# Forming the Strassen-style activation sums in transposed layout at the entry of the up, mix and second up products

A Trainium2 kernel in Tile, reviewed for correctness before it was run.

## The reference

~~~python
import jax, jax.numpy as jnp
from jax import lax
import numpy as np
D_MODEL = 1024
BATCH = 1
SEQ = 1024
DEPTH = 1
HEAD_DIM = 64
HEADS_PER_GROUP = 4
DILATED_GROUPS = ((128, 1), (512, 4), (2048, 16))
N_GROUPS = len(DILATED_GROUPS)
N_ATTN_HEADS = N_GROUPS * HEADS_PER_GROUP
ATTN_WIDTH = N_ATTN_HEADS * HEAD_DIM
ATTN_OUT_WIDTH = HEADS_PER_GROUP * HEAD_DIM
ROT_DIM = HEAD_DIM // 4
ROPE_THETA = 500000.0
BLOCK = 128
POOL_WINDOWS = (2, 4, 8, 16)
POOL_GROUP_WIDTH = 128
POOL_WIDTH = len(POOL_WINDOWS) * POOL_GROUP_WIDTH
N_BRANCHES = 2
IN_WIDTH = 3 * ATTN_WIDTH + POOL_WIDTH + N_BRANCHES * D_MODEL
D_FF = 2816
RMS_EPS = 1e-6
kernel_name = "hybrid_dilated_attn_pool_macaron_block"
def rms_norm(x, g):
    xf = x.astype(jnp.float32)
    y = xf * lax.rsqrt(jnp.mean(xf * xf, axis=-1, keepdims=True) + RMS_EPS)
    return (y * g.astype(jnp.float32)).astype(x.dtype)
def swiglu(x, w1, w3, w2):
    return (jax.nn.silu(x @ w1) * (x @ w3)) @ w2
def rope_tables(seq):
    pos = jnp.arange(seq, dtype=jnp.float32)
    inv = ROPE_THETA ** (-jnp.arange(0, ROT_DIM, 2, dtype=jnp.float32) / ROT_DIM)
    ang = pos[:, None] * inv[None, :]
    return jnp.cos(ang), jnp.sin(ang)
def apply_partial_rope(x, cos, sin):
    xf = x.astype(jnp.float32)
    half = ROT_DIM // 2
    x1, x2 = xf[..., :half], xf[..., half:ROT_DIM]
    c, s = cos[None, :, None, :], sin[None, :, None, :]
    out = jnp.concatenate([x1 * c - x2 * s, x2 * c + x1 * s, xf[..., ROT_DIM:]], axis=-1)
    return out.astype(x.dtype)
def dilated_window_attention(q, k, v, window, dilation):
    B, S, H, Dh = q.shape
    r = dilation
    L = S // r
    n_back = window // r
    nb = -(-L // BLOCK)
    Lp = nb * BLOCK
    def to_blocks(t):
        t = t.reshape(B, L, r, H, Dh).transpose(0, 2, 1, 3, 4)
        t = jnp.pad(t, ((0, 0), (0, 0), (0, Lp - L), (0, 0), (0, 0)))
        return t.reshape(B, r, nb, BLOCK, H, Dh)
    def band(t):
        prev = jnp.pad(t[:, :, :-1], ((0, 0), (0, 0), (1, 0), (0, 0), (0, 0), (0, 0)))
        return jnp.concatenate([prev, t], axis=3)
    qb = to_blocks(q)
    kk = band(to_blocks(k))
    vv = band(to_blocks(v))
    s = jnp.einsum('brnqhd,brnkhd->brnhqk', qb, kk).astype(jnp.float32) * (Dh ** -0.5)
    qi = jnp.arange(BLOCK)[:, None]
    kj = jnp.arange(2 * BLOCK)[None, :]
    dist = qi + BLOCK - kj
    key_pos = (jnp.arange(nb)[:, None, None] - 1) * BLOCK + kj[None]
    allowed = (dist >= 0)[None] & (dist <= n_back)[None] & (key_pos >= 0)
    s = jnp.where(allowed[None, None, :, None], s, -jnp.inf)
    m = jnp.max(s, axis=-1, keepdims=True)
    p = jnp.exp(s - m)
    l = jnp.sum(p, axis=-1, keepdims=True)
    o = jnp.einsum('brnhqk,brnkhd->brnqhd', p, vv.astype(jnp.float32)) / jnp.swapaxes(l, 3, 4)
    lse = (m + jnp.log(l))[..., 0]
    o = o.reshape(B, r, Lp, H, Dh)[:, :, :L].transpose(0, 2, 1, 3, 4).reshape(B, S, H, Dh)
    lse = lse.transpose(0, 1, 2, 4, 3).reshape(B, r, Lp, H)[:, :, :L].transpose(0, 2, 1, 3).reshape(B, S, H)
    return o, lse
def dilated_mixture_attention(q, k, v):
    B, S = q.shape[:2]
    cos, sin = rope_tables(S)
    q = apply_partial_rope(q, cos, sin)
    k = apply_partial_rope(k, cos, sin)
    outs, lses = [], []
    for g, (window, dilation) in enumerate(DILATED_GROUPS):
        hs = slice(g * HEADS_PER_GROUP, (g + 1) * HEADS_PER_GROUP)
        o, lse = dilated_window_attention(q[:, :, hs], k[:, :, hs], v[:, :, hs], window, dilation)
        outs.append(o)
        lses.append(lse)
    alpha = jax.nn.softmax(jnp.stack(lses, axis=0), axis=0)
    o = jnp.sum(alpha[..., None] * jnp.stack(outs, axis=0), axis=0)
    return o.reshape(B, S, ATTN_OUT_WIDTH).astype(v.dtype)
def multiscale_pool(p, w_pool, pool_scale):
    B, S, C = p.shape
    pf = p.astype(jnp.float32)
    cs0 = jnp.concatenate([jnp.zeros((B, 1, C), jnp.float32), jnp.cumsum(pf, axis=1)], axis=1)
    outs = []
    for gi, win in enumerate(POOL_WINDOWS):
        cs = slice(gi * POOL_GROUP_WIDTH, (gi + 1) * POOL_GROUP_WIDTH)
        c = cs0[..., cs]
        lagged = jnp.pad(c[:, :S - win + 1], ((0, 0), (win - 1, 0), (0, 0)))
        cnt = jnp.minimum(jnp.arange(1, S + 1), win).astype(jnp.float32)[None, :, None]
        outs.append((c[:, 1:] - lagged) / cnt - pf[..., cs])
    d = jnp.stack(outs, axis=2).astype(p.dtype)
    y = jnp.einsum('bsgc,gcd->bsgd', d, w_pool).reshape(B, S, C)
    return y * pool_scale
def setup_inputs(seed: int = 0) -> dict:
    key = jax.random.key(seed)
    ks = jax.random.split(key, 20)
    f32 = jnp.float32
    def nrm(k, shape, fan_in):
        return jax.random.normal(k, shape, f32) * (fan_in ** -0.5)
    def gain(k, shape):
        return 1.0 + 0.02 * jax.random.normal(k, shape, f32)
    L = DEPTH
    return {
        "x": jax.random.normal(ks[0], (BATCH, SEQ, D_MODEL), f32),
        "ffn1_norm": gain(ks[1], (L, D_MODEL)),
        "ffn1_w1": nrm(ks[2], (L, D_MODEL, D_FF), D_MODEL),
        "ffn1_w3": nrm(ks[3], (L, D_MODEL, D_FF), D_MODEL),
        "ffn1_w2": nrm(ks[4], (L, D_FF, D_MODEL), D_FF),
        "mix_norm": gain(ks[5], (L, D_MODEL)),
        "w_in": nrm(ks[6], (L, D_MODEL, IN_WIDTH), D_MODEL),
        "w_branch_attn": nrm(ks[7], (L, ATTN_OUT_WIDTH, D_MODEL), ATTN_OUT_WIDTH),
        "w_branch_pool": nrm(ks[8], (L, POOL_WIDTH, D_MODEL), POOL_WIDTH),
        "pool_w": nrm(ks[9], (L, len(POOL_WINDOWS), POOL_GROUP_WIDTH, POOL_GROUP_WIDTH), POOL_GROUP_WIDTH),
        "pool_scale": gain(ks[10], (L, POOL_WIDTH)),
        "w_out": nrm(ks[11], (L, D_MODEL, D_MODEL), D_MODEL),
        "ffn2_norm": gain(ks[12], (L, D_MODEL)),
        "ffn2_w1": nrm(ks[13], (L, D_MODEL, D_FF), D_MODEL),
        "ffn2_w3": nrm(ks[14], (L, D_MODEL, D_FF), D_MODEL),
        "ffn2_w2": nrm(ks[15], (L, D_FF, D_MODEL), D_FF),
        "final_norm": gain(ks[16], (D_MODEL,)),
    }
def reference(x, ffn1_norm, ffn1_w1, ffn1_w3, ffn1_w2, mix_norm, w_in, w_branch_attn, w_branch_pool,
              pool_w, pool_scale, w_out, ffn2_norm, ffn2_w1, ffn2_w3, ffn2_w2, final_norm):
    B, S, D = x.shape
    h = x
    for l in range(DEPTH):
        h = h + 0.5 * swiglu(rms_norm(h, ffn1_norm[l]), ffn1_w1[l], ffn1_w3[l], ffn1_w2[l])
        u = rms_norm(h, mix_norm[l])
        proj = u @ w_in[l]
        o = 0
        q = proj[..., o:o + ATTN_WIDTH].reshape(B, S, N_ATTN_HEADS, HEAD_DIM); o += ATTN_WIDTH
        k = proj[..., o:o + ATTN_WIDTH].reshape(B, S, N_ATTN_HEADS, HEAD_DIM); o += ATTN_WIDTH
        v = proj[..., o:o + ATTN_WIDTH].reshape(B, S, N_ATTN_HEADS, HEAD_DIM); o += ATTN_WIDTH
        pz = proj[..., o:o + POOL_WIDTH]; o += POOL_WIDTH
        gates = jax.nn.sigmoid(proj[..., o:o + N_BRANCHES * D_MODEL].reshape(B, S, N_BRANCHES, D_MODEL))
        y_attn = dilated_mixture_attention(q, k, v) @ w_branch_attn[l]
        y_pool = multiscale_pool(pz, pool_w[l], pool_scale[l]) @ w_branch_pool[l]
        merged = gates[:, :, 0] * y_attn + gates[:, :, 1] * y_pool
        h = h + merged @ w_out[l]
        h = h + 0.5 * swiglu(rms_norm(h, ffn2_norm[l]), ffn2_w1[l], ffn2_w3[l], ffn2_w2[l])
    return rms_norm(h, final_norm)
_drawn_inputs = setup_inputs
def setup_inputs(seed=0):
    import zlib
    import numpy as np
    out = dict(_drawn_inputs(seed))
    spreads = {}
    factors = {'ffn1_norm': 6.117,
     'mix_norm': 5.766,
     'pool_scale': 17.093,
     'ffn2_norm': 24.269,
     'final_norm': 8.19}
    for name, (base, spread) in spreads.items():
        noise = np.random.default_rng([zlib.crc32(name.encode()), seed]).standard_normal(out[name].shape)
        drawn = base * np.exp(spread * noise) if base else spread * noise
        out[name] = __import__('jax').numpy.asarray(drawn.astype(out[name].dtype))
    for name, factor in factors.items():
        out[name] = (out[name] * factor).astype(out[name].dtype)
    return out
~~~

## The kernel before

This version passed the check below.

Parts that the change does not touch are left out, as marked.

~~~python
import math
from contextlib import ExitStack
import numpy as np
import concourse.bass as bass
import concourse.tile as tile
from concourse import mybir
from concourse._compat import with_exitstack
F32 = mybir.dt.float32
F32R = mybir.dt.float32r
AF = mybir.ActivationFunctionType
OP = mybir.AluOpType
AX = mybir.AxisListType
P = 128
S = 1024
D = 1024
NT = S // P
KT = D // P
DFF = 2816
NFT = DFF // P
EPS = 1e-6
HALF = 512
HD = 64
SC = HD ** -0.5
GROUPS = 3
HPAIRS = 2
POOL_WINDOWS = (2, 4, 8, 16)
NEG = -1.0e30
RAW_BUFS = 7
TMP_BUFS = 3
# ... lines 30 to 36 left out
class Stream:
    def __init__(self, nc, pool):
        self.nc, self.pool = nc, pool
        self.pieces, self.tiles = [], {}
        self.depth = self.n_loaded = self.n_used = self.n_back = self.end = 0
    def load(self):
        while self.n_loaded < min(self.end, self.n_back + self.depth):
            j = self.n_loaded
            src, shape, *place = self.pieces[j]
            t = self.pool.tile([P, 1024], F32, tag="raw", bufs=RAW_BUFS, name=f"raw{j}") if not place else place[0](f"raw{j}")
# ... lines 47 to 65 left out
NPAIR = NFT // 2
PAIRS = [slice(j, min(j + 2, NPAIR)) for j in range(0, NPAIR, 2)]
class Product:
    def __init__(self, left, right, loads, drops, to):
        self.left, self.right, self.loads, self.drops, self.to = left, right, loads, drops, to
DOWN = [
# ... lines 72 to 79 left out
MIX = []
# ... lines 81 to 85 left out
AHEAD = 4
# ... lines 87 to 119 left out
):
    nc = tc.nc
    ve, ac, gp, pe = nc.vector, nc.scalar, nc.gpsimd, nc.tensor
    def sbuf(name, side="left", bufs=1):
        return tc.tile_pool(name=name, bufs=bufs, side=side, reuse_waits="tile")
# ... lines 125 to 127 left out
    psum = ctx.enter_context(tc.tile_pool(name="psum", bufs=4, space=bass.MemoryType.PSUM))
    dram = ctx.enter_context(tc.tile_pool(name="dram", bufs=1, space=bass.MemoryType.DRAM))
    def bank(tag, name):
        return psum.tile([P, HALF], F32, tag=tag, name=name)
    def tmp(name):
        return keep.tile([P, 1024], F32, tag="tmp", bufs=TMP_BUFS, name=name)
    def row(name):
        return keep.tile([P, 1024], F32, tag="raw", bufs=RAW_BUFS, name=name)
    def h_tile(name):
        return keep.tile([P, D], F32, tag="h", bufs=NT, name=name)
    consts.tile([P, 24], F32, name="pad")
    ident = consts.tile([P, P], F32, name="ident")
    ones = consts.tile([P, P], F32, name="ones")
    mhalf = consts.tile([P, 1], F32, name="mhalf")
    consts.tile([P, 32], F32, name="pad2")
# ... lines 143 to 145 left out
    h_dram = [[dram.tile([P, D], F32, name=f"h{i}_dram{t}") for t in range(NT)] for i in range(2)]
    def load_gain(src, name):
        t = keep.tile([P, D], F32, tag="gain", bufs=1, name=f"gain_{name}")
# ... lines 149 to 176 left out
    LATE = [([(pool_w, (512,))], None, 512)] + [([(w_ab[d], (768,))], None, 768) for d in range(KT)]
# ... lines 178 to 183 left out
    late_w = [dram.tile([P, 2, late[2]], F32, name=f"late_w{i}") for i, late in enumerate(LATE)]
# ... lines 185 to 194 left out
    def squares(t, out):
        inv[t] = small.tile([P, 2], F32, tag="nst", name=f"nst_{t}")
        ac.activation(out, h[t], AF.Square, accum_out=inv[t][:, 0:1])
    def inverse(t):
        st = inv[t]
        ve.tensor_scalar(st[:, 0:1], st[:, 0:1], 1.0 / D, EPS, op0=OP.mult, op1=OP.add)
        gp.tensor_tensor(st[:, 1:2], st[:, 0:1], mhalf, op=OP.pow)
    def scaled(t, out, gain):
        ve.scalar_tensor_tensor(out, h[t], inv.pop(t)[:, 1:2], gain, op0=OP.mult, op1=OP.mult)
# ... lines 204 to 211 left out
    SUMS = ("t4", "b22", "b11", "t2", "b21", "t3", "t1")
    LOWS, HIGHS = slice(0, HALF), slice(HALF, S)
    def sums_of_x(pool, name, order, **kw):
        return {
            s: tuple(pool.tile([P, 4, HALF], F32R, name=f"x{part}_{s}_{name}", **kw) for part in ("hi", "lo"))
            for s in order
        }
    class Sevens:
        def __init__(self, name, X, fw, fs=None):
            self.name, self.X, self.fw, self.fs = name, X, fw, fs or fw
            self.n_lo = 0
        def half_tile(self, tag, n):
            return self.fs.tile([P, HALF], F32, tag=tag, bufs=4, name=f"{tag}_{self.name}{n}")
        def split(self, src, n, eng=None):
            w = self.fw.tile([P, 2, HALF], F32R, tag="wc", bufs=4, name=f"wc_{self.name}{n}")
            ac.activation(w[:, 0], src, AF.Copy)
            self.n_lo += 1
            eng = eng or (ve if self.n_lo % 3 == 0 else gp)
            eng.tensor_tensor(w[:, 1], src, w[:, 0].bitcast(F32), op=OP.subtract)
            return w
        def product(self, p, w, x, start=True):
            hi, lo = self.X[x]
            for k in range(4):
                r = slice(k * P, (k + 1) * P)
                for q, (a, b) in enumerate(three((w[:, 0, r], w[:, 1, r]), (hi[:, k, :], lo[:, k, :]))):
                    pe.matmul(p, a, b, start=(start and k == 0 and q == 0), stop=(k == 3 and q == 2),
                              skip_group_check=not start)
    ORDER = (1, 6, 2, 7, 5, 4, 3)
    class Quad:
        def __init__(self, sv, n):
            self.sv, self.n = sv, n
            self.a = []
            self.bank, self.w = {}, {}
        def get(self):
            r = raws.get()
            self.a += [r[:, :HALF], r[:, HALF:]]
        def operand(self, m, eng=None):
            if not self.a or (m not in (1, 2) and len(self.a) == 2):
                self.get()
            a11, a12 = self.a[:2]
            a21, a22 = self.a[2:] or (None, None)
            n, half_tile = self.n, self.sv.half_tile
            if m == 1:
                src = a11
# ... lines 256 to 259 left out
            elif m == 6:
                self.s1 = half_tile("s", f"{n}1")
                ve.tensor_tensor(self.s1, a21, a22, op=OP.add)
                self.s2 = half_tile("s", f"{n}2")
                ve.tensor_tensor(self.s2, self.s1, a11, op=OP.subtract)
                src = self.s2
            elif m == 7:
                src = half_tile("s", f"{n}3")
                ve.tensor_tensor(src, a11, a21, op=OP.subtract)
            elif m == 5:
                src = self.s1
            else:
                src = half_tile("s", f"{n}4")
                ve.tensor_tensor(src, a12, self.s2, op=OP.subtract)
            self.w[m] = self.sv.split(src, f"{n}{m}", eng)
        def run(self, m, back=True):
            if m not in self.w:
                self.operand(m)
            w, n = self.w.pop(m), self.n
            x = {1: "b11", 2: "b21", 3: "b22", 4: "t4", 5: "t1", 6: "t2", 7: "t3"}[m]
            key = {1: "x", 2: "x", 5: "v", 3: "v"}.get(m, m)
            if m not in (2, 3):
                self.bank[key] = bank("mm" if key in ("x", "v") else "acc", f"u_{self.sv.name}{n}{m}")
            self.sv.product(self.bank[key], w, x, start=m not in (2, 3))
            if m == 3 and back:
                raws.back(2)
            return self.bank[key]
    class Rows:
        def __init__(self, X, what, src, t, tag="acc"):
            q = t % 4
            self.hi, self.lo = (v[:, :, q * P:(q + 1) * P] for v in X[what])
            p = bank(tag, f"x_{what}_{t}")
            self.p = p.rearrange("p (k q) -> p k q", k=4)
            for k in range(4):
                pe.transpose(self.p[:, k, :], src[:, k * P:(k + 1) * P], ident)
            ac.activation(self.hi, self.p, AF.Copy)
        def lower(self):
            ve.tensor_tensor(self.lo, self.p, self.hi.bitcast(F32), op=OP.subtract)
    class Entry:
        def __init__(self, sv, todo, low, more):
            self.sv, self.todo, self.low, self.more = sv, todo, low, more
            self.banks = {}
        def operand(self, i):
            if i < len(self.todo):
                self.todo[i][0].operand(self.todo[i][1], gp)
        def out(self, i):
            self.todo[i][2](self.todo[i][1], self.banks.pop(i))
        def product(self, i):
            self.banks[i] = self.todo[i][0].run(self.todo[i][1])
        def run(self, high, after, first=0):
            X = self.sv.X
            y = high(4, 1)
            for t in range(4, NT):
                i = first + 2 * (t - 4)
                k = i + 1
                self.product(i)
                if t + 1 < NT:
                    high(t + 1, 0)
                lo = self.low[t - 4]
                b11, b21, b12, b22 = lo[:, LOWS], lo[:, HIGHS], y[:, LOWS], y[:, HIGHS]
                s = Rows(X, "b22", b22, t)
                t1, t3 = b11, b21
                t2, t4 = (self.sv.half_tile("s", f"{n}_{t}") for n in ("t2", "t4"))
                ve.tensor_tensor(t1, b12, b11, op=OP.subtract)
                ve.tensor_tensor(t2, b22, t1, op=OP.subtract)
                ve.tensor_tensor(t4, t2, b21, op=OP.subtract)
                gp.tensor_tensor(t3, b22, b12, op=OP.subtract)
                s.lower()
                self.operand(i + 2)
                self.out(i)
                self.product(k)
                self.operand(k + 2)
                rs = [Rows(X, what, src, t) for what, src in (("t1", t1), ("t2", t2), ("t4", t4), ("t3", t3))]
                if t + 1 < NT:
                    y = high(t + 1, 1)
                for r in rs:
                    r.lower()
                self.out(k)
                after(t)
                if t >= NT - 2:
                    self.more(t - NT + 2)
    class Pair:
        def __init__(self, sv, j, sums, early=False, spare=False):
            self.sv, self.j, self.sums = sv, j, sums
            self.place_of = [h_tile if spare else tmp, h_tile if early else tmp]
            self.u2 = (lambda n: h_tile(f"u2_{n}")[:, :HALF]) if spare else (lambda n: sv.half_tile("u", n))
            self.y = []
            self.A, self.B = Quad(sv, f"{j}a"), Quad(sv, f"{j}b")
            self.u = {}
        def place(self, row, cols):
            while len(self.y) <= row:
                self.y.append(self.place_of[len(self.y)](f"y_{self.sv.name}{self.j}_{len(self.y)}"))
            return self.y[row][:, cols]
        def a(self, m):
# ... lines 354 to 356 left out
        def a_out(self, m, p):
            lows, highs = slice(0, HALF), slice(HALF, S)
            u2 = self.place(0, highs)
            if m == 1:
                ac.activation(u2, p, AF.Copy)
            elif m == 6:
                ve.tensor_tensor(u2, p, u2, op=OP.add)
            elif m == 2:
                ac.activation(self.place(0, lows), p, AF.Silu)
            elif m == 7:
                ve.tensor_tensor(self.place(1, lows), p, u2, op=OP.add)
            elif m == 5:
                c22 = self.place(1, highs)
                ve.tensor_tensor(c22, p, self.place(1, lows), op=OP.add)
                ac.activation(c22, c22, AF.Silu)
            elif m == 4:
                u3 = self.place(1, lows)
                ve.scalar_tensor_tensor(u3, p, -1.0, u3, op0=OP.mult, op1=OP.add)
                ac.activation(u3, u3, AF.Silu)
            else:
                ve.tensor_tensor(u2, p, u2, op=OP.add)
                ac.activation(u2, u2, AF.Silu)
        def b_out(self, m, p):
            lows, highs = slice(0, HALF), slice(HALF, S)
            u, j = self.u, self.j
            if m == 1:
                u[2] = self.u2(f"{j}2")
                ac.activation(u[2], p, AF.Copy)
            elif m == 6:
                ve.tensor_tensor(u[2], p, u[2], op=OP.add)
# ... lines 387 to 389 left out
            elif m == 7:
                u[3] = self.sv.half_tile("u", f"{j}3")
                ve.tensor_tensor(u[3], p, u[2], op=OP.add)
            elif m == 5:
                c = self.sv.half_tile("u", f"{j}4")
                ve.tensor_tensor(c, p, u[3], op=OP.add)
                d = self.place(1, highs)
# ... lines 397 to 408 left out
        def parts(self, place=None):
            j, y = self.j, self.y
            lows, highs = slice(0, HALF), slice(HALF, S)
            a11, a21, a12, a22 = (y[0][:, lows], y[0][:, highs], y[1][:, lows], y[1][:, highs])
            def spill(m, src):
                nc.sync.dma_start(self.sums[m][j // 2][:, j % 2, :], src)
            both = (place or row)(f"gb_{self.sv.name}{j}")
            spill(2, a11)
            spill(3, a22)
# ... lines 418 to 420 left out
            yield
            ve.tensor_tensor(a21, a21, a11, op=OP.subtract)
            ve.tensor_tensor(a12, a12, a22, op=OP.subtract)
            spill(6, a12)
            spill(5, a21)
            e = both[:, lows] if place else self.sv.half_tile("u", f"{j}5")
            ve.tensor_tensor(e, a11, a22, op=OP.add)
            spill(0, e)
    def up(sv, sums, between, name, room, begun):
        with tc.manual_schedule():
            last = ORDER[-1]
# ... lines 432 to 495 left out
    def spilled(name):
        return [
            [dram.tile([P, js.stop - js.start, HALF], F32, name=f"gs_{name}{m}_{js.start}") for js in PAIRS]
            for m in range(7)
        ]
    class Down:
        def __init__(self, name, sums, half_tile, pair):
            self.name, self.sums, self.half_tile = name, sums, half_tile
            self.parts = pair.parts(self.place)
# ... lines 505 to 511 left out
        def place(self, name):
            return self.dp.tile([P, 1024], F32, tag="sum", bufs=1, name=name)
        def load(self, i, alloc=None):
            alloc = alloc or (tmp if i > 3 else lambda n: self.dp.tile([P, 1024], F32, tag="g", bufs=2, name=n))
# ... lines 516 to 519 left out
        def split(self, side, srcs, n):
            hi, lo = (
                self.dp.tile([P, 2, HALF], F32R, tag=f"{side}{part}", bufs=3, name=f"{side}{part}_{self.name}{n}")
# ... lines 523 to 575 left out
        def run(self, pool, after, tick=None):
            def half_tile(tag, n):
                return pool.tile([P, HALF], F32, tag=tag, bufs=4, name=f"{tag}_{self.name}{n}")
# ... lines 579 to 609 left out
    gain1 = consts.tile([P, KT], F32, name="gain1")
    warm = consts.tile([P, 1], F32, name="warm")
    cnt = consts.tile([P, 4, 16], F32, name="cnt")
    psc = consts.tile([P, 4], F32, name="psc")
    nc.scalar.dma_start(gain1, ffn1_norm)
    ac.activation(warm, mhalf, AF.Silu)
    scope = ExitStack()
    X = sums_of_x(scope.enter_context(sbuf("x1")), "f1", SUMS)
# ... lines 618 to 622 left out
    gain_row = keep.tile([P, D], F32, tag="gain", bufs=1, name="gain_ffn1")
# ... lines 624 to 626 left out
    def load_all():
        nc.scalar.dma_start(ident, c_ident)
        load_rows(0, 1, 2, 3)
        raws.depth = 2
# ... lines 631 to 639 left out
        raws.load()
    def pre_run(sv, todo, first, low):
        return Entry(sv, [(*((q.A, m, q.a_out), (q.B, m, q.b_out))[k],) for q, m in todo for k in range(2)], low,
                     lambda n: first.A.operand((6, 7)[n]))
    def begin_up1():
        load_all()
        idle = bank("mm", "idle")
        def keep_on(n):
            for _ in range(n):
                pe.matmul(idle[:, :P], ones, ones, start=True, stop=True)
        def widen(b):
            k = slice(4 * b, 4 * b + 4)
            ve.tensor_copy(columns[:, k], gain1[:, k, None].to_broadcast([P, 4, P]))
        def gains(b):
            p = bank("acc", f"gain{b}")
            for k in range(4):
                pe.transpose(p[:, k * P:(k + 1) * P], columns[:, 4 * b + k], ident)
            return p
        r = {}
        def rows(t, what, c):
            scaled_part(t, c, gain_row)
            r[t] = Rows(X, what, h[t][:, c], t)
        keep_on(12)
        widen(0)
# ... lines 664 to 667 left out
        keep_on(2)
        ve.tensor_copy(gain_row[:, LOWS], g[0])
        squares(1, square)
        squares(2, square)
        rows(0, "b11", LOWS)
        inverse(1)
        keep_on(2)
        inverse(2)
        squares(3, square)
        rows(1, "b11", LOWS)
        r[0].lower()
        keep_on(3)
        rows(2, "b11", LOWS)
        inverse(3)
        r[1].lower()
        keep_on(3)
        pairs = [Pair(sv1, j, sums, True, j == 2) for j in range(3)]
        entry = pre_run(sv1, [(q, m) for m in (1, 2) for q in pairs[:2]] + [(pairs[2], m) for m in (1, 2)],
                        pairs[0], h[:4])
        entry.operand(0)
        rows(3, "b11", LOWS)
        r[2].lower()
        keep_on(2)
        r[3].lower()
        ve.tensor_copy(gain_row[:, HIGHS], g[1])
        entry.product(0)
        entry.operand(1)
        square2 = columns_tile
        squares(4, square2)
        for t in (0, 1):
            rows(t, "b21", HIGHS)
        entry.product(1)
        entry.out(0)
        entry.operand(2)
        entry.operand(3)
        inverse(4)
        r[0].lower()
        for t in (2, 3):
            rows(t, "b21", HIGHS)
            r[t - 1].lower()
        entry.product(2)
        entry.out(1)
        squares(5, square2)
        r[3].lower()
        entry.product(3)
        entry.operand(4)
        entry.out(2)
        entry.operand(5)
        entry.out(3)
        def high(t, part):
            if part == 0:
                inverse(t)
                return
            scaled(t, h[t], gain_row)
            return h[t]
        def after(t):
            if t + 2 < NT:
                squares(t + 2, square2)
            if t == 5:
                raws.depth = 8
# ... lines 728 to 735 left out
    def room1():
        scope.close()
        X_mix.update(sums_of_x(mstack.enter_context(sbuf("xa")), "mix", ("b21", "b11")))
        return down_room("f1")
    def load_residual():
# ... lines 741 to 754 left out
    qk_dram = [dram.tile([2, 2, HD, S], F32, name=f"qk{u}") for u in range(HPAIRS * GROUPS)]
    rot_dram = [[dram.tile([2, 2, 2, 16, HALF], F32, name=f"rot{u}_{n}") for n in range(2)]
                for u in range(HPAIRS * GROUPS)]
    table_dram = [dram.tile([P, 2, HALF], F32, name=f"table{g}") for g in range(GROUPS)]
    v_dram = [dram.tile([P, 2, S], F32, name=f"v{u}") for u in range(HPAIRS * GROUPS)]
    pool_dram = [dram.tile([P, 2, S], F32, name=f"pool{g}") for g in range(4)]
    gate_dram = [dram.tile([P, 2, S], F32, name=f"gate{d}") for d in range(KT)]
# ... lines 762 to 773 left out
    class Mix:
        def __init__(self, sv, q):
            self.kind, self.g, self.hp = MIX[q]
            self.q = q
            self.quad = Quad(sv, f"m{q}")
            self.order = self.g if self.kind in ("qk", "v") else 0
            self.y, self.then = [], None
        def place(self, row_, half):
            while len(self.y) <= row_:
                n = f"y_m{self.q}_{len(self.y)}"
                early = self.q < 2 and not self.y
                self.y.append(fm.tile([P, S], F32, tag="y", bufs=2, name=n) if early else h_tile(n))
            return by_tiles(self.order, self.y[row_], half)
        def out(self, m, p):
            p = from_bank(self.order, p)
            gate = self.kind == "gate"
            if m == 1:
                ac.activation(self.place(0, 1), p, AF.Copy)
            elif m == 6:
                u2 = self.place(0, 1)
                ve.tensor_tensor(u2, p, u2, op=OP.add)
            elif m == 2:
                ac.activation(self.place(0, 0), p, AF.Sigmoid if gate else AF.Copy)
            elif m == 7:
                ve.tensor_tensor(self.place(1, 0), p, self.place(0, 1), op=OP.add)
# ... lines 799 to 845 left out
        def turn(self):
            yield 1
            for hp in range(HPAIRS):
                u = hp * GROUPS + self.g
                parts = [keep.tile([P, S], F32R, tag="h", bufs=NT, name=f"v{u}_{part}") for part in range(2)]
# ... lines 851 to 862 left out
        def window(self):
            yield 1
            for a in range(2):
# ... lines 866 to 877 left out
                st = small.tile([P, 16], F32, tag="pst", name=f"pst{g}")
# ... lines 879 to 903 left out
    def load_pool_w():
        pool_w_in.append(fm.tile([P, 2, HALF], F32R, tag="y", bufs=2, name="pool_w"))
        nc.sync.dma_start(pool_w_in[0].bitcast(F32), late_w[0])
    tables = {}
    def load_table(g):
        tables[g] = keep.tile([P, 2, HALF], F32, tag="gain", bufs=1, name=f"table{g}_in")
        nc.sync.dma_start(tables[g], table_dram[g])
    def split_late(i):
# ... lines 912 to 916 left out
        if op is None:
            hi = keep.tile([P, 1024], F32R, tag="tmp", bufs=TMP_BUFS, name=f"late_hi{i}")[:, :n]
        else:
            hi = flat[1].bitcast(F32R)
            for c in (LOWS, HIGHS):
                ve.tensor_tensor(w[:, c], w[:, c], flat[1][:, c], op=op)
                yield 1
        lo = w.bitcast(F32R)
        for c in range(0, n, HALF):
            c = slice(c, min(c + HALF, n))
            ac.activation(hi[:, c], w[:, c], AF.Copy)
            gp.tensor_tensor(lo[:, c], w[:, c], hi[:, c].bitcast(F32), op=OP.subtract)
            yield 1
        yield 1
# ... lines 931 to 944 left out
    def split_ring(u, n):
        hi, lo, y = ring[u][n // 2]
        c = (LOWS, HIGHS)[n % 2]
        ac.activation(hi[:, c], y[:, c], AF.Copy)
        gp.tensor_tensor(lo[:, c], y[:, c], hi[:, c].bitcast(F32), op=OP.subtract)
    def first_ring():
        load_ring(0, lambda dt, n: keep.tile([P, S], dt, tag="h", bufs=NT, name=n))
# ... lines 952 to 955 left out
    def part_tile(name):
        return keep.tile([P, S], F32R, tag="h", bufs=NT, name=name)
    def row_part(name):
        return keep.tile([P, S], F32R, tag="raw", bufs=RAW_BUFS, name=name)
# ... lines 960 to 975 left out
    def mix_operand(k):
        if k < len(items):
            q, m = items[k]
            if q == len(mixes):
                mixes.append(Mix(svm, q))
            mixes[q].quad.operand(m, None if k > 1 else gp)
    entry = Entry(svm, [(q.quad, m, q.out) for j in (0, 2) for m in (1, 2) for q in mixes[j:j + 2]], h[:4],
                  mix_operand)
    with sbuf("steps1", "right") as pool:
        rows_y = {}
        def own_row(n):
            return pool.tile([P, D], F32, tag="row", bufs=3, name=n)
# ... lines 988 to 991 left out
        def widen(g):
            wide[g] = own_row(f"wide{g}").rearrange("p (s j t a c) -> p s j t a c", s=2, j=4, t=2, a=4)
            for s in range(2):
                for t in range(2):
                    src = given[0][:, g * NT + 4 * t:g * NT + 4 * t + 4, None, 16 * s:16 * s + 16]
                    gp.tensor_copy(wide[g][:, s, :, t], src.to_broadcast([P, 4, 4, 16]))
        def make_table(g, tag):
            tab = own_row(f"table{g}").rearrange("p (s c) -> p s c", s=2)
            for s in range(2):
                p = bank(tag, f"table{g}_{s}")
                for j in range(4):
                    pe.transpose(p[:, j * P:(j + 1) * P], wide[g][:, s, j].rearrange("p t a c -> p (t a c)"),
                                 ident)
                ac.activation(tab[:, s, :], p, AF.Copy)
            nc.scalar.dma_start(table_dram[g], tab)
        def rows_first(t, tag):
            rs = [Rows(X_mix, "b11", h[t][:, LOWS], t, tag), Rows(X_mix, "b21", h[t][:, HIGHS], t, tag)]
            for r in rs:
                r.lower()
        def after1(m, t):
            if m == len(DOWN) - 3:
                nc.sync.dma_start(h_dram[0][t], h[t])
                squares(t, own_row(f"square{t}"))
            elif m == len(DOWN) - 1:
                nc.sync.dma_start(h_dram[0][4 + t], h[4 + t])
                if t < 3:
                    rows_y[4 + t] = tmp(f"hn_mix{4 + t}")
                    squares(4 + t, rows_y[4 + t])
                if 0 < t < 3:
                    inverse(3 + t)
        def scale_in_place(t):
            scaled(t, h[t], gains_of[0])
        tasks = {
            4: [(load_rope,), (load_small,)],
            9: [(widen, 0)],
            10: [(make_table, 0, "mm")],
            15: [(widen, 1)],
            16: [(make_table, 1, "acc")],
            21: [(widen, 2)],
            22: [(make_table, 2, "mm")],
# ... lines 1032 to 1035 left out
            35: [(scale_in_place, 3), (rows_first, 2, "mm")],
            37: [(rows_first, 3, "acc")],
            39: [(entry.operand, 0), (entry.operand, 1)],
        }
# ... lines 1040 to 1045 left out
    dstack.close()
    X_mix.update(sums_of_x(mstack.enter_context(sbuf("xb")), "mix", ("b22", "t2", "t3", "t1", "t4")))
    def high_mix(t, part):
        if part == 0:
# ... lines 1050 to 1058 left out
    with tc.manual_schedule():
# ... lines 1060 to 1062 left out
        for k in range(len(items) + 4):
# ... lines 1064 to 1086 left out
            if k == 7 * 12:
                tables.clear()
                mask = keep.tile([P, 384], F32, tag="gain", bufs=1, name="mask")
# ... lines 1090 to 1099 left out
    y_pool = [left_b.enter_context(sbuf(f"pool{g}")).tile([P, 2, S], F32R, name=f"pool_in{g}") for g in range(4)]
# ... lines 1101 to 1108 left out
    def w_o_tile(i):
        w_o_parts[i] = wo_pools[i // 2 % 2].tile([P, 2, 2, HALF], F32R, tag="wo", bufs=2, name=f"w_o{i}")
# ... lines 1111 to 1133 left out
    def load_whole(i):
        w_o_in[i] = load_block(DOWN[i // 2].right[0], i % 2, row, f"w_o_in{i}")
    def split_whole(i, eng):
        w, src = w_o_tile(i), w_o_in.pop(i)
        ac.activation(w[:, 0], src, AF.Copy)
# ... lines 1139 to 1144 left out
    N = len(slots)
    uses = [hp * GROUPS + g for hp, g, i in slots if i == 0]
    def ring_tile(dt, name):
        return rings.tile([P, S], dt, tag="ring", bufs=8, name=name)
    stats = [att_small.tile([P, GROUPS, NT, 4], F32, name=f"stats{hp}") for hp in range(HPAIRS)]
    own_stats = {}
    st_dram = [[dram.tile([S, 4], F32, name=f"st{hp}_{g}") for g in range(GROUPS)] for hp in range(HPAIRS)]
# ... lines 1152 to 1165 left out
    def make_factors(hp, eng):
        st = stats[hp]
        m, l = st[:, :, :, 0:2], st[:, :, :, 2:4]
        top = att_small.tile([P, 1, NT, 2], F32, name=f"top{hp}")
        w = att_small.tile([P, GROUPS, NT, 2], F32, name=f"w{hp}")
        f = att_small.tile([P, GROUPS, NT, 2], F32, name=f"f{hp}")
# ... lines 1172 to 1183 left out
        f_of[hp] = sums_o.tile([P, GROUPS, NT * 2, HD], F32, tag="f", bufs=1, name=f"f_of{hp}")
# ... lines 1185 to 1202 left out
    T = {}
# ... lines 1204 to 1215 left out
    def masked(s):
# ... lines 1217 to 1223 left out
        else:
            if i == 0:
                own_stats[hp, g] = att_small.tile([P, NT, 4], F32, name=f"own_stats{hp}_{g}")
            st = own_stats[hp, g][:, i, :]
        e = ep.tile([P, 4 * P], F32, tag="e", bufs=4, name=f"e{s}")
# ... lines 1229 to 1258 left out
    def split_p(q):
        tiles, n = pair(q)
        hi = a2.tile([P, 2 * HALF], F32R, tag="ehi", name=f"ehi{q}")
        lo = a2.tile([P, 2 * HALF], F32R, tag="elo", name=f"elo{q}")
# ... lines 1263 to 1289 left out
    def gather(s):
# ... lines 1291 to 1294 left out
        if i == 0:
            own[hp, g] = sums_o.tile([P, S], F32, tag="o", bufs=HPAIRS * GROUPS, name=f"o{hp}_{g}")
# ... lines 1297 to 1299 left out
    att_parts = {}
    def combine(hp, half, adds, lower):
        c = (LOWS, HIGHS)[half]
        o = [own[hp, g][:, c] for g in range(GROUPS)]
# ... lines 1304 to 1314 left out
    by_pool = [dram.tile([P, S], F32, name=f"by_pool{d}") for d in range(KT)]
# ... lines 1316 to 1360 left out
    MERGE_AHEAD = 5
    EVENS, ODDS = range(0, KT, 2), range(1, KT, 2)
# ... lines 1363 to 1371 left out
    def merge(k):
# ... lines 1373 to 1385 left out
        if (half, d % 2) not in merged:
            merged[half, d % 2] = late["merged"].tile([P, 4, HALF], F32, name=f"merged{half}_{d % 2}")
# ... lines 1388 to 1501 left out
    LEFT = {
        0: ((0, 0), (1, 1), OP.add), 1: ((1, 0), (1, 1), OP.add), 2: ((0, 0),), 3: ((1, 1),),
        4: ((0, 0), (0, 1), OP.add), 5: ((1, 0), (0, 0), OP.subtract), 6: ((0, 1), (1, 1), OP.subtract),
    }
    STEPS = 2 * len(DOWN)
    ops, banks = {}, {}
    def scratch(n):
        return op.tile([P, D], F32, tag="sum", bufs=2, name=n)
    lefts = {}
    def sum_o(i):
# ... lines 1512 to 1515 left out
        if len(srcs) > 1:
            lefts[i] = scratch(f"o_sum{i}").rearrange("p (a c) -> p a c", a=2)
            for q in range(2):
                gp.tensor_tensor(lefts[i][:, q], srcs[0][:, q], srcs[1][:, q], op=left[2])
    def hi_o(i):
        ops[i] = tuple(op.tile([P, 2, HALF], F32R, tag=f"a{part}", bufs=3, name=f"o_{part}{i}") for part in ("hi", "lo"))
        ac.activation(ops[i][0], lefts[i], AF.Copy)
    def lo_o(i):
        hi, lo = ops[i]
        ve.tensor_tensor(lo, lefts.pop(i), hi.bitcast(F32), op=OP.subtract)
    def split_o(i):
        hi_o(i)
        lo_o(i)
    def multiply_o(i, t):
        m, st = divmod(i, 2)
        if m not in banks:
            banks[m] = [bank(("acc", "mm")[m % 2], f"wo{m}_{q}") for q in range(4)]
        w, ts = w_o_parts[i], slice(t * P, (t + 1) * P)
        for j in range(2):
            for q, (l, r) in enumerate(three(tuple(v[:, j, ts] for v in ops[i]), tuple(w[:, v, j] for v in range(2)))):
                pe.matmul(banks[m][t], l, r, start=(st == 0 and j == 0 and q == 0), stop=(st == 1 and j == 1 and q == 2))
    def add_o(m, t):
        for (th, n), sign in DOWN[m].to:
            hs = h[4 * th + t][:, n * HALF:(n + 1) * HALF]
            if sign > 0:
                ve.tensor_tensor(hs, banks[m][t], hs, op=OP.add)
            else:
                ve.scalar_tensor_tensor(hs, banks[m][t], -1.0, hs, op0=OP.mult, op1=OP.add)
    def step_o(i, ts=range(4)):
        for t in ts:
            multiply_o(i, t)
        if 3 in ts and (i + 3) // 2 in (2, 3, 4, 6) and i + 3 < STEPS:
            load_w_o(i + 3)
    def adds_o(m, ts):
        for t in ts:
            add_o(m, t)
    def rows_first2(t):
        return [Rows(X2, "b11", h[t][:, LOWS], t), Rows(X2, "b21", h[t][:, HIGHS], t)]
    def scaled2(t):
        scaled(t, h[t] if t < 4 else rows_y[t], gain2)
    def lower(rs):
        for r in rs:
            r.lower()
    with tc.manual_schedule():
        for k in range(6):
            merge(k)
            if k == 3:
                sum_o(0)
                sum_o(1)
                split_o(0)
            if k > 1:
                reload(k - 2)
        split_o(1)
        step_o(0)
        sum_o(2)
        for k in range(6, 11):
            merge(k)
            if k in (7, 9):
                load_whole(2 + (k - 7) // 2)
# ... lines 1575 to 1584 left out
        for t in range(4, NT):
            reload(t)
        X2.update(sums_of_x(late["xa"], "f2", ("b21", "b11")))
        for i in range(2, STEPS - 4):
            step_o(i)
# ... lines 1590 to 1606 left out
        inverse(1)
        scaled2(0)
        hi_o(STEPS - 1)
        inverse(2)
        scaled2(1)
        inverse(3)
        scaled2(2)
        scaled2(3)
        lo_o(STEPS - 1)
        step_o(STEPS - 4)
        raws.end = len(raws.pieces)
        raws.depth = 4
        raws.load()
        r = [rows_first2(t) for t in range(2)]
        step_o(STEPS - 3, range(2))
        lower(r[0])
        lower(r[1])
        r.append(rows_first2(2))
        step_o(STEPS - 3, range(2, 4))
        lower(r[2])
        r.append(rows_first2(3))
        adds_o(m - 1, range(2))
        lower(r[3])
        adds_o(m - 1, range(2, 4))
        entry2.operand(0)
        entry2.operand(1)
        for t in range(4):
            for i in (STEPS - 2, STEPS - 1):
                multiply_o(i, t)
            add_o(m, t)
            nc.sync.dma_start(h_dram[1][4 + t], h[4 + t])
            if t < 3:
                rows_y[4 + t] = tmp(f"hn_f2_{4 + t}")
                squares(4 + t, rows_y[4 + t])
            if t > 0:
                inverse(3 + t)
            if t == 2:
                scaled2(4)
        wo.close()
        m1.close()
        sv2.fs = fs.enter_context(sbuf("fs2", "right"))
        X2.update(sums_of_x(x2.enter_context(sbuf("x2b")), "f2", ("t2", "t3", "t1", "t4", "b22")))
        raws.depth = 5
        raws.load()
# ... lines 1651 to 1674 left out
    def own_row(n):
        return pool.tile([P, D], F32, tag="row", bufs=2, name=n)
    def after2(m, t):
        if m != len(DOWN) - 3 and m != len(DOWN) - 1:
            return
        if m == len(DOWN) - 1:
            t += 4
        rows = slice(t * P, (t + 1) * P)
        if t < NT - 1:
            nc.sync.dma_start(out[rows, :], norm_rows(t, final_gain, "n4", own_row if t < 4 else row))
            return
        y = row("hn_last")
        st = small.tile([P, 4], F32, tag="nlast", name="nst_last")
        for j in range(2):
            c = slice(j * HALF, (j + 1) * HALF)
            ac.activation(y[:, c], h[t][:, c], AF.Square, accum_out=st[:, j:j + 1])
        ve.tensor_scalar(st[:, 0:1], st[:, 0:1], 1.0 / D, EPS, op0=OP.mult, op1=OP.add)
        ve.scalar_tensor_tensor(st[:, 2:3], st[:, 1:2], 1.0 / D, st[:, 0:1], op0=OP.mult, op1=OP.add)
        gp.tensor_tensor(st[:, 3:4], st[:, 2:3], mhalf, op=OP.pow)
        for j in range(2):
            c = slice(j * HALF, (j + 1) * HALF)
            ve.scalar_tensor_tensor(y[:, c], h[t][:, c], st[:, 3:4], final_gain[:, c],
                                    op0=OP.mult, op1=OP.mult)
# ... lines 1698 to 1703 left out
def _constants():
    f = np.float32
    ident = np.eye(P, dtype=f)
    q, k = np.arange(P)[:, None], np.arange(P)[None, :]
    mask = np.zeros((P, 384), f)
# ... lines 1709 to 1758 left out
_ORDER = [
# ... lines 1760 to 1763 left out
def kernel(**inputs):
# ... lines 1765 to 1769 left out
    for name in _ORDER:
        v = np.ascontiguousarray(given[name])
        arrays[f"in_{name}_dram"] = v
        args.append(nc.dram_tensor(f"in_{name}_dram", v.shape, mybir.dt.from_np(v.dtype), kind="ExternalInput").ap())
    args.append(nc.dram_tensor("out_0_dram", (S, D), F32, kind="ExternalOutput").ap())
# ... lines 1775 to 1779 left out
~~~

## The change

The entry of each seven-product block needs the activations and their sums t1 to t4 in transposed form. Instead of forming the sums in row layout and transposing each one, the new code transposes only the four quarters b11, b21, b12 and b22 and does the additions on the transposed data. The transposed b11 and b21 are copied from PSUM back over the matching halves of `h[t]` by `Rows.keep`. A new `Parts` class splits the SBUF sums into high and low parts without using the tensor engine. This removes three of the five transpose groups per token tile in `Entry.run`.

~~~diff
--- before.py
+++ after.py
@@ -287,15 +287,25 @@
     class Rows:
         def __init__(self, X, what, src, t, tag="acc"):
             q = t % 4
             self.hi, self.lo = (v[:, :, q * P:(q + 1) * P] for v in X[what])
-            p = bank(tag, f"x_{what}_{t}")
+            p = self.flat = bank(tag, f"x_{what}_{t}")
             self.p = p.rearrange("p (k q) -> p k q", k=4)
             for k in range(4):
                 pe.transpose(self.p[:, k, :], src[:, k * P:(k + 1) * P], ident)
             ac.activation(self.hi, self.p, AF.Copy)
         def lower(self):
             ve.tensor_tensor(self.lo, self.p, self.hi.bitcast(F32), op=OP.subtract)
+        def keep(self, dst):
+            ac.activation(dst.rearrange("p (k q) -> p k q", k=4), self.p, AF.Copy)
+    class Parts:
+        def __init__(self, X, what, src, t, eng):
+            q, self.eng = t % 4, eng
+            self.hi, self.lo = (v[:, :, q * P:(q + 1) * P] for v in X[what])
+            self.src = src.rearrange("p (k q) -> p k q", k=4)
+            ac.activation(self.hi, self.src, AF.Copy)
+        def lower(self):
+            self.eng.tensor_tensor(self.lo, self.src, self.hi.bitcast(F32), op=OP.subtract)
     class Entry:
         def __init__(self, sv, todo, low, more):
             self.sv, self.todo, self.low, self.more = sv, todo, low, more
             self.banks = {}
@@ -314,25 +324,29 @@
                 k = i + 1
                 self.product(i)
                 if t + 1 < NT:
                     high(t + 1, 0)
-                lo = self.low[t - 4]
-                b11, b21, b12, b22 = lo[:, LOWS], lo[:, HIGHS], y[:, LOWS], y[:, HIGHS]
-                s = Rows(X, "b22", b22, t)
-                t1, t3 = b11, b21
-                t2, t4 = (self.sv.half_tile("s", f"{n}_{t}") for n in ("t2", "t4"))
-                ve.tensor_tensor(t1, b12, b11, op=OP.subtract)
-                ve.tensor_tensor(t2, b22, t1, op=OP.subtract)
-                ve.tensor_tensor(t4, t2, b21, op=OP.subtract)
-                gp.tensor_tensor(t3, b22, b12, op=OP.subtract)
-                s.lower()
+                b11, b21 = (self.low[t - 4][:, c] for c in (LOWS, HIGHS))
+                p12 = bank("acc", f"x_b12_{t}")
+                for j in range(4):
+                    c = slice(j * P, (j + 1) * P)
+                    pe.transpose(p12[:, c], y[:, c], ident)
+                s = Rows(X, "b22", y[:, HIGHS], t)
+                t1, t2 = (self.sv.half_tile("s", f"{n}_{t}") for n in ("t1", "t2"))
+                ve.tensor_tensor(t1, p12, b11, op=OP.subtract)
+                ve.tensor_tensor(t2, s.flat, t1, op=OP.subtract)
+                rs = [Parts(X, "t2", t2, t, ve)]
+                gp.tensor_tensor(b11, t2, b11, op=OP.subtract)
+                ve.tensor_tensor(b21, t2, b21, op=OP.subtract)
+                rs[0].lower()
                 self.operand(i + 2)
                 self.out(i)
                 self.product(k)
                 self.operand(k + 2)
-                rs = [Rows(X, what, src, t) for what, src in (("t1", t1), ("t2", t2), ("t4", t4), ("t3", t3))]
                 if t + 1 < NT:
                     y = high(t + 1, 1)
+                s.lower()
+                rs = [Parts(X, what, src, t, eng) for what, src, eng in (("t1", t1, ve), ("t4", b21, ve), ("t3", b11, gp))]
                 for r in rs:
                     r.lower()
                 self.out(k)
                 after(t)
@@ -691,8 +705,10 @@
         r[3].lower()
         ve.tensor_copy(gain_row[:, HIGHS], g[1])
         entry.product(0)
         entry.operand(1)
+        for t in range(4):
+            r[t].keep(h[t][:, LOWS])
         square2 = columns_tile
         squares(4, square2)
         for t in (0, 1):
             rows(t, "b21", HIGHS)
@@ -708,8 +724,10 @@
         entry.product(2)
         entry.out(1)
         squares(5, square2)
         r[3].lower()
+        for t in range(4):
+            r[t].keep(h[t][:, HIGHS])
         entry.product(3)
         entry.operand(4)
         entry.out(2)
         entry.operand(5)
@@ -1007,8 +1025,10 @@
         def rows_first(t, tag):
             rs = [Rows(X_mix, "b11", h[t][:, LOWS], t, tag), Rows(X_mix, "b21", h[t][:, HIGHS], t, tag)]
             for r in rs:
                 r.lower()
+            for r, c in zip(rs, (LOWS, HIGHS)):
+                r.keep(h[t][:, c])
         def after1(m, t):
             if m == len(DOWN) - 3:
                 nc.sync.dma_start(h_dram[0][t], h[t])
                 squares(t, own_row(f"square{t}"))
@@ -1552,11 +1572,13 @@
     def rows_first2(t):
         return [Rows(X2, "b11", h[t][:, LOWS], t), Rows(X2, "b21", h[t][:, HIGHS], t)]
     def scaled2(t):
         scaled(t, h[t] if t < 4 else rows_y[t], gain2)
-    def lower(rs):
+    def lower(t, rs):
         for r in rs:
             r.lower()
+        for r, c in zip(rs, (LOWS, HIGHS)):
+            r.keep(h[t][:, c])
     with tc.manual_schedule():
         for k in range(6):
             merge(k)
             if k == 3:
@@ -1618,16 +1640,16 @@
         raws.depth = 4
         raws.load()
         r = [rows_first2(t) for t in range(2)]
         step_o(STEPS - 3, range(2))
-        lower(r[0])
-        lower(r[1])
+        lower(0, r[0])
+        lower(1, r[1])
         r.append(rows_first2(2))
         step_o(STEPS - 3, range(2, 4))
-        lower(r[2])
+        lower(2, r[2])
         r.append(rows_first2(3))
         adds_o(m - 1, range(2))
-        lower(r[3])
+        lower(3, r[3])
         adds_o(m - 1, range(2, 4))
         entry2.operand(0)
         entry2.operand(1)
         for t in range(4):
~~~

## The check

The check is the build for the chip, then a run in the instruction-level simulator with its race detector on. The run must end, and the outputs must be finite and agree with the reference within bounds. The ways it can end:

A. it passes
B. a data race: two accesses to the same memory (SBUF, PSUM or DRAM) that nothing orders, a PSUM bank conflict among them
C. a semaphore race: a wait that different increments can meet, or an increment or clear that is not ordered with a wait and can change what the wait sees
D. deadlock or hang: instructions wait on each other for ever, whether the build finds the cycle, the simulator stops, or the run times out
E. NaN or inf turns up in an output or on the way
F. wrong values: finite, but they differ from the reference by more than the check allows
G. a read of memory that was never written or still holds another tile's data, or an access out of bounds
H. the build refuses the kernel: no space, an operand or instruction that the hardware rules do not allow, or a check of the builder such as low-precision accumulation
I. the chip stops the program with an error

## The review, before the run

**PSUM slots in `begin_up1`: least trusted.** `bank` draws from `psum` with `bufs=4`, so each of the tags "acc" and "mm" has four slots. `keep` is a new last reader of a `Rows` bank, so it moves the point where the slot comes free.

The "acc" tiles in program order are gain0, gain1, then `r[0]` to `r[3]` for "b11".
- `gains(b)` uses `bank("acc", f"gain{b}")`. Both calls must fall in the four omitted lines after `widen(0)`, because every later line up to the use of `g[1]` is shown.
- gain0 is freed by `ve.tensor_copy(gain_row[:, LOWS], g[0])`, before `rows(0, …)`.
- gain1 is freed only by `ve.tensor_copy(gain_row[:, HIGHS], g[1])`, which stands after `r[3].lower()`.

Before the change, `r[0].lower()` freed a slot ahead of `rows(3, "b11", LOWS)`. The peak was gain1 plus three rows, which is four.

After the change, `r[t].keep(h[t][:, LOWS])` for all four t stands after `entry.product(0)` and `entry.operand(1)`. When `rows(3, …)` makes its first transpose, gain1, `r[0]`, `r[1]` and `r[2]` are all live. The fifth tile has no slot.

Every possible release lies behind that tile.
- The gain1 copy follows `r[3].lower()` on the Vector engine, and that reads the bank of `r[3]`.
- The keeps follow the `ac.activation(self.hi, self.p, AF.Copy)` of `r[3]` on the Scalar engine, and that waits for the same transposes.

In code order this is a cycle. Free reordering could hoist the gain1 copy or a keep and escape. However, `up` takes `begun` and opens `with tc.manual_schedule()`, and the hand-placed `keep_on` calls only make sense in a fixed order. The call itself is not shown, which is the remaining doubt.

**Second half of `begin_up1`.** The four "b21" rows fill exactly four "acc" slots and gain1 is gone. Products 0 to 3 all have m = 1 and use "mm". The keeps precede the next "acc" request. Safe.

**`Entry.run` banks.** Each trip opens `p12` and `s`. `p12` ends at t1 and `s` at `s.lower()`, both inside the trip. The products have m = 1 or 2 and use "mm". The peak is two of four.

**"s" half tiles.** There are two per trip (t1, t2), as before (t2, t4). At t = 6 `more` adds s1 and s2; at t = 7 t1 and t2 take the other two slots and are released before operand 7. Safe.

**`rows_first` and `lower(t, rs)`.** Each call finishes both keeps before the next `Rows` needs the slots. In the w_o tail, rows 0 and 1 fill four "acc" slots and both are released before row 2. Product 6 opens its "acc" banks after `lower(3, r[3])`. Safe.

**Overwriting `h[t]`.** These rows were already scaled in place and then overwritten by t1 and t3 in the old `Entry.run`. In the mix, `h_dram[0][t]` is stored first. LOWS is kept before HIGHS is scaled, but the column ranges are disjoint. Safe.

**Layout and algebra.** `flat` and `dst` share the `(k q)` order. Token tiles t−4 and t pair as before. t3 = t2 − b11 = b22 − b12, and t4 = t2 − b21. Only rounding differs.

**In-place t3 and t4.** t2 depends on t1, which read b11, so the gpsimd write to b11 follows that read. b21 is read and written by one instruction.

**Engine rules.** Each Vector subtraction has at most one PSUM input, and gpsimd touches SBUF only. The PSUM page of the Trainium skill forbids two engines in one bank even for two reads. The `s.hi` copy and the t2 subtraction form such a pair, as do `lower` and `keep`; Tile's bank tracking should order them.

**Uninitialised reads.** All four k blocks of `p12` and `s` are transposed before use. The X tiles exist before `run`.

A 0.12, B 0.03, C 0.01, D 0.77, E 0.01, F 0.03, G 0.01, H 0.02, I 0.00

Forecast: D.

## The result

The version deadlocked.

~~~text
DeadlockException: Deadlock detected!
Tile raw6_549 (needed by I-550, InstDMACopy from kernel.py::56) is waiting for a slot of tag 'h' of pool 'keep' (bufs=8); all of that tag's slots are held by x0_132, x1_133, x2_134, x3_135, x4_136, x5_137, x6_138, x7_139.
Tile gain_mix_3150 (needed by I-3151, InstDMACopy from kernel.py::149) is waiting for a slot of tag 'gain' of pool 'keep' (bufs=1); all of that tag's slots are held by gain_ffn1_140.
Tile raw9_779 (needed by I-780, InstDMACopy from kernel.py::56) is waiting for a slot of tag 'raw' of pool 'keep' (bufs=7); all of that tag's slots are held by raw0_195, raw1_197, raw2_200, raw3_203, raw4_207, raw5_209, raw8_777.
Tile x_b11_3_290 (needed by I-291, InstMatmult from kernel.py::294) is waiting for a slot of tag 'acc' of pool 'psum' (bufs=4); all of that tag's slots are held by gain1_235, x_b11_0_248, x_b11_1_263, x_b11_2_274.
If the tiles on a line above must be live at the same time, raise bufs= for their tag or give some of them another tag.
  line 1797, in kernel: with tile.TileContext(nc) as tc:
~~~

## The repair

A later version passed the same check. Against the failing version:

~~~diff
--- before.py
+++ after.py
@@ -664,21 +664,21 @@
         def widen(b):
             k = slice(4 * b, 4 * b + 4)
             ve.tensor_copy(columns[:, k], gain1[:, k, None].to_broadcast([P, 4, P]))
         def gains(b):
             p = bank("acc", f"gain{b}")
             for k in range(4):
                 pe.transpose(p[:, k * P:(k + 1) * P], columns[:, 4 * b + k], ident)
             return p
         r = {}
-        def rows(t, what, c):
+        def rows(t, what, c, tag="acc"):
             scaled_part(t, c, gain_row)
-            r[t] = Rows(X, what, h[t][:, c], t)
+            r[t] = Rows(X, what, h[t][:, c], t, tag)
         keep_on(12)
         widen(0)
         squares(0, square)
         widen(1)
         inverse(0)
         g = [gains(b) for b in range(2)]
         keep_on(2)
         ve.tensor_copy(gain_row[:, LOWS], g[0])
         squares(1, square)
@@ -693,19 +693,19 @@
         keep_on(3)
         rows(2, "b11", LOWS)
         inverse(3)
         r[1].lower()
         keep_on(3)
         pairs = [Pair(sv1, j, sums, True, j == 2) for j in range(3)]
         entry = pre_run(sv1, [(q, m) for m in (1, 2) for q in pairs[:2]] + [(pairs[2], m) for m in (1, 2)],
                         pairs[0], h[:4])
         entry.operand(0)
-        rows(3, "b11", LOWS)
+        rows(3, "b11", LOWS, "mm")
         r[2].lower()
         keep_on(2)
         r[3].lower()
         ve.tensor_copy(gain_row[:, HIGHS], g[1])
         entry.product(0)
         entry.operand(1)
         for t in range(4):
             r[t].keep(h[t][:, LOWS])
         square2 = columns_tile
~~~

## Which parts matter

Each of these was run through the same check:

- only the part of the repair at lines 673 to 675 (from `def rows(t, what, c):`) of the failing version: deadlocked, as before

## Why

The fault is in `begin_up1`, at `rows(3, "b11", LOWS)`. At that point five PSUM tiles of tag "acc" must be live, and `psum` has `bufs=4`. The last of the message's four "Tile" lines shows this. `x_b11_3_290` waits at kernel.py::294, the `pe.transpose` in `Rows`. The four slots are held by `gain1_235`, `x_b11_0_248`, `x_b11_1_263` and `x_b11_2_274`.

The code order is:
- `g = [gains(b) for b in range(2)]` takes two "acc" slots. The copy from `g[0]` releases gain0 before the first row.
- `rows(0, …)`, `rows(1, …)` and `rows(2, …)` follow, with `r[0].lower()` and `r[1].lower()` among them.
- `rows(3, "b11", LOWS)` comes next and is the waiter.
- Then come `r[2].lower()`, `r[3].lower()`, the copy from `g[1]`, `entry.product(0)` and `entry.operand(1)`.
- The new loop `for t in range(4): r[t].keep(h[t][:, LOWS])` comes last.

A tile is released only after all its accessors. Before the change, `lower()` was the last reader of a row bank, so rows 0 and 1 were free by `rows(3, …)`. gain1, row 2 and row 3 made three live tiles. The change makes `keep` the last reader and places all four keeps after `rows(3, …)`, so the count becomes five.

Every holder's release stands behind the waiter:
- The gain1 copy follows `r[3].lower()` on the Vector engine, and that reads row 3's bank.
- The keeps follow row 3's own `ac.activation(self.hi, self.p, AF.Copy)` on the Scalar engine, which waits for row 3's transposes.

Those transposes wait for a slot, so the cycle is closed.

The repair has two hunks. The deciding line is `rows(3, "b11", LOWS, "mm")`, which puts the fifth tile on another tag. The hunk at lines 673 to 675 only gives `rows` a `tag` parameter defaulting to "acc". Run alone, it deadlocked as before. It is needed so that the call can pass a tag. The call line without it was not run, and as written it would hand a fourth argument to a three-parameter function.

The repair cures the fault, because the "mm" tag has room:
- `idle` ends with the `keep_on(2)` after `rows(3, …)`.
- `entry.product(0)` takes one "mm" bank, so with `idle` and row 3 the count is at most three.
- Row 3's keep precedes `entry.product(1)` in code order.

The other three lines of the message (tags 'h', 'gain' and 'raw') are DMA loads waiting for slots. The repair changes nothing about those tags, and the repaired version passed, so these waits followed from the stall.

The evidence does not show the line that calls `begin_up1`, so the manual schedule there is inferred. The deadlock agrees with it, since nothing was hoisted to break the cycle. Placing the first keeps ahead of `rows(3, …)` might also have worked (not run).

## On a chip

The build stopped with `DeadlockException`, so there was no program to run on a chip. The shortage is real all the same: five live tiles in four slots, in this order, cannot make progress, and the Trainium skill's "Debugging Trainium Hangs" page names an unsatisfiable set of dependencies as a usual cause of kernel hangs. That a chip would hang on such an order is inferred from the code and that page, not run.

## The review in hindsight

The review was right about the letter, the tile and the four holders. The deciding step was to treat `keep` as "a new last reader of a `Rows` bank" and then count tag "acc" at `rows(3, …)`: "gain1, `r[0]`, `r[1]` and `r[2]` are all live. The fifth tile has no slot." It then checked each possible release on its own engine and found all of them behind the waiter. The tool message lists exactly those holders.

One count was wrong, without effect. For the old version it said "The peak was gain1 plus three rows, which is four." Both `r[0].lower()` and `r[1].lower()` stand before `rows(3, …)`, so gain1, row 2 and row 3 made three. The old code had a slot to spare, and the change used two more.

The review left open whether the order there is fixed, because the call to `begin_up1` is left out above. The result agrees with its reading.

## What to carry to other kernels

When a change adds a later reader to a tile from a pool with few slots, count the tag again at every allocation between the old last reader and the new one. Include long-lived neighbours on the same tag, here gain1. Then, where the engines' order is fixed as under `tc.manual_schedule()`, check whether each holder's release stands, on its own engine, behind an instruction that depends on the waiting one; free reordering could otherwise hoist the release. In a deadlock message with several lines, look for the wait whose holders cannot be released without the waiter itself; the other lines may only follow from it.
